# A change to a kernel

A Trainium2 kernel in raw Bass. Each change is traced through the code before it is run; then its result is given, and at the end why.

## The inputs

From the reference program:

~~~python
D_MODEL = 1024
BATCH = 1
SEQ = 256
DEPTH = 2
GRID_W = 64
CTX_LEN = 256
N_MIXERS = 2
GLA_HEADS = 4
GLA_DK = D_MODEL // 2
GLA_DV = D_MODEL
GLA_DK_HEAD = GLA_DK // GLA_HEADS
GLA_DV_HEAD = GLA_DV // GLA_HEADS
GLA_LOW_RANK = 16
GLA_GATE_NORM = 16.0
GLA_CHUNK = 64
ROPE_BASE = 10000.0
NA_HEADS = 16
NA_HEAD_DIM = D_MODEL // NA_HEADS
NA_KH = 8
NA_KW = 16
D_FF = 2816
CONV_W = 3
EPS = 1e-6
DEPTH_2 = 1
N_META = 16
D_MIX = D_MODEL
D_HYENA = D_MIX // 2
D_HGRN = D_MIX - D_HYENA
HYENA_ORDER = 2
SHORT_CONV = 3
FILTER_EMB = 33
FILTER_BANDS = (FILTER_EMB - 1) // 2
FILTER_HIDDEN = 64
DECAY_TARGET = 1e-2
FAST_DECAY_PCT = 0.3
SLOW_DECAY_PCT = 1.5
HGRN_HEAD_DIM = 128
HGRN_HEADS = D_HGRN // HGRN_HEAD_DIM
CHUNK = 64
N_GROUPS = 8
EXPERTS_PER_GROUP = 8
N_EXPERTS = N_GROUPS * EXPERTS_PER_GROUP
TOP_K = 2
D_EXPERT = D_MODEL // 2
MOE_BLOCK = 128
D_HYENA_PROJ = (HYENA_ORDER + 1) * D_HYENA
D_HGRN_PROJ = 5 * D_HGRN
D_IN_PROJ = D_HYENA_PROJ + D_HGRN_PROJ
def setup_inputs(seed=0):
    out = dict(first_inputs(seed))
    for name, value in second_inputs(seed + 1).items():
        if name != "x":
            out[name + "_2"] = value
    return out
def setup_inputs(seed=0):
    import zlib
    import numpy as np
    out = dict(_drawn_inputs(seed))
    spreads = {}
    factors = {'norm1_g': 3.395,
     'norm2_g': 3.411,
     'ffn_conv_b': 3.646,
     'gla_a_b': 3.18,
     'gla_norm_g': 5.121,
     'na_rpb': 7.567,
     'conv_b_2': 2.674,
     'filt_freq_2': 6.135,
     'hyena_norm_2': 5.34,
     'lb_fwd_2': 8.0,
     'lb_bwd_2': 8.0,
     'hgrn_norm_2': 6.954,
     'norm_mix_2': 3.166,
     'norm_ffn_2': 4.088,
     'norm_final_2': 5.642}
    for name, (base, spread) in spreads.items():
        noise = np.random.default_rng([zlib.crc32(name.encode()), seed]).standard_normal(out[name].shape)
        drawn = base * np.exp(spread * noise) if base else spread * noise
        out[name] = __import__('jax').numpy.asarray(drawn.astype(out[name].dtype))
    for name, factor in factors.items():
        out[name] = (out[name] * factor).astype(out[name].dtype)
    return out
~~~

## The kernel

This version passes the check below. Parts that the changes do not touch are left out, as marked.

~~~python
from contextlib import ExitStack
import numpy as np
import concourse.bass as bass
from concourse import mybir
F32 = mybir.dt.float32
F32R = mybir.dt.float32r
I32 = mybir.dt.int32
U32 = mybir.dt.uint32
ALU = mybir.AluOpType
ACT = mybir.ActivationFunctionType
AX_X = mybir.AxisListType.X
P = 128
D = 1024
DC = D // P
# ... lines 15 to 18 left out
HEADS = 4
CH = 64
# ... lines 21 to 26 left out
HY = 512
HC = HY // P
EMB, HID = 33, 64
NE, NG, EPG = 64, 8, 8
DE = 512
# ... lines 32 to 34 left out
GE = P // 32
NGRP = NE // GE
EXTRA = (2 * NT - 1) // WIN
MIDDLE = NGRP // 2
KEY = 512
NSLOT = 8
# ... lines 41 to 50 left out
DFT_N = 512 + TAIL_M
COLS = [("c2", 2 * DC), ("n1", 2 * DC), ("n2", 2 * DC), ("fin", DC), ("ada_b2", 2 * 96),
        ("fcw", 2 * 3 * FC), ("fcb", 2 * FC), ("gab", 2 * HEADS), ("gng", 2),
        ("cw2", 3 * 12), ("cb2", 12), ("skip", 2 * HC), ("hyn", HC), ("lb", 16), ("hgn", HEADS),
# ... lines 55 to 63 left out
KR = {"desc": (0, 8), "eio": (8, NE), "iota": (8 + NE, P)}
KR_N = 8 + NE + P
ADA_N = 6 * D // 512
# ... lines 67 to 69 left out
def first_block_slabs():
    out = []
    def add(kind, layer, index, kc, w, free, slot, after=None):
        out.append((kind, layer, index, kc, w, free, slot, after))
    def wide(kind, slots, frees, order=None):
        for s, f in enumerate(frees):
            add(kind, 0, order[s] if order else s, DC, 512, f, slots[s])
    for g in range(ADA_EARLY):
        add("ada_w", 0, g, DC, 512, ("ada_mm", g + 1), g)
    wide("gla_w_in", [0, 1, 2, 3, 0, 1], [("gla_qk_mm", 4), ("gla_qk_mm", 8), ("gla_v_mm", 8), ("gla_v_mm", 16), ("gla_r_mm", 8), ("gla_r_mm", 16)])
    for g in range(ADA_EARLY, 2 * ADA_N):
        i = g - ADA_EARLY
        add("ada_w", g // ADA_N, g % ADA_N, DC, 512, ("ada_mm", g + 1), i % 3, ("gla_r_mm", 16) if i == 2 else None)
    wide("gla_w_out", [2, 0], [("proj_mm", 4), ("proj_mm", 8)])
    turn = [0]
    def slot():
        turn[0] += 1
        return (1, 3, 2, 0)[(turn[0] - 1) % 4]
    def ffn(l):
        for j in range(FC // 2):
            add("ffn_w_in", l, j, DC, 512, ("ffn_in_mm", 44 * l + 4 * j + 4), slot(), ("gla_y_tr", HEADS) if l == 0 and j == 1 else None)
        for m in range(DC):
            add("ffn_w_out", l, m, FC, P, ("ffn_out_mm", 8 * l + m + 1), slot())
    def cycled(kind, frees, order=None):
        wide(kind, [slot() for _ in frees], frees, order)
    ffn(0)
    cycled("na_w_qkv", [("na_q_mm", 4), ("na_q_mm", 8), ("na_k_mm", 4), ("na_k_mm", 8), ("na_v_mm", 8), ("na_v_mm", 16)])
    cycled("na_w_out", [("proj_mm", 12), ("proj_mm", 16)])
    ffn(1)
    cycled("w_in_2", [("hy_mm", 4), ("hy_mm", 8), ("hy_mm", 12), ("hg_mm", 4), ("hg_mm", 8), ("hg_mm", 12), ("hg_v_mm", 6), ("hg_v_mm", 10)],
           [0, 1, 2, 4, 5, 3, 6, 7])
    cycled("w_out_2", [("proj_mm", 19), ("proj_mm", 20)])
    return out
def build(nc, d, out):
    ctx = ExitStack()
    with ctx:
        def sb(name, shape, dt=F32):
            return ctx.enter_context(nc.sbuf_tensor("s_" + name, shape, dt))
        def sb_both(name, shape):
            with nc.sbuf_tensor("s_" + name, shape, F32) as plain:
                pass
            return plain, sb(name + "_r", shape, F32R)
        class Sems(dict):
            def __missing__(self, name):
                self[name] = ctx.enter_context(nc.semaphore(name))
                return self[name]
# ... lines 116 to 122 stand in the diff
        rstd = sb("rstd", [P, TT])
        cols = sb("cols", [P, NCOL])
        ka = sb("ka", [P, KA_N])
        ones = sb("ones", [P, 4, P])
        one1 = sb("one1", [P, P])
        eps = sb("eps", [P, 1])
        g12 = sb("g12", [P, DC])
        meta = ones[:, 1, :].rearrange("p (c n) -> p c n", n=N_META)
        meta_sq = ones[:, 2, :].rearrange("p (c n) -> p c n", n=N_META)
        mod = sb("mod", [P, 2, 48, 2])
        modA = sb("modA", [P, 2, 2, DC, 2])
        AW = (nc.sbuf_bytes_remaining // 4 if not callable(nc.sbuf_bytes_remaining) else nc.sbuf_bytes_remaining() // 4) - 64
        arena, arena_r = sb_both("arena", [P, AW])
        def carve(start=0, tensor=None, limit=None):
            at = [start]
            flat = arena if tensor is None else tensor
            def take(*shape):
# ... lines 140 to 142 left out
                assert at[0] <= (limit or AW), (at[0], AW)
# ... lines 144 to 159 left out
        g_qk, g_v = t(8, TT), t(4, D)
# ... lines 161 to 168 left out
        assert t.at[0] + DC * 48 <= AW
# ... lines 170 to 172 left out
        g_w_hi = [tr(DC, 256) for _ in range(2)] + [ring_r[2][:, 2048 * k:2048 * k + 2048].rearrange("p (c n) -> p c n", n=256) for k in range(2)]
# ... lines 174 to 176 left out
        g_r = ring[3][:, :].rearrange("p (t n) -> p t n", n=D)
# ... lines 178 to 189 left out
        assert f_at + DC * TT <= w_at and f_at - 4 * TT + (FC - DC) * TT <= w_at - 320
# ... lines 191 to 207 left out
        n_q, n_k, n_v, n_bias, n_s01 = t(DC, NT), t(DC, TT), t(4, D), t(4, TT), t(2, TT)
        assert t.at[0] <= f_at
# ... lines 210 to 212 left out
        assert t.at[0] <= w_at
# ... lines 214 to 216 left out
        hflat = hT[:, :, :].rearrange("p a b -> p (a b)")
        xflat = xT[:, :, :].rearrange("p a b -> p (a b)")
        zT = xflat[:, 0:DC * NT].rearrange("p (a b) -> p a b", b=NT)
        h2T = hflat[:, 0:DC * T2].rearrange("p (a b) -> p a b", b=T2)
        w_dft = xflat[:, DC * T2:DC * T2 + 3 * DFT_N].rearrange("p (a b) -> p a b", b=DFT_N)
        w_inv = hflat[:, DC * T2:DC * T2 + 5 * T2].rearrange("p (a b) -> p a b", b=T2)
# ... lines 223 to 225 left out
        q_q, q_k, q_lf, q_g, q_v = t(HEADS, T2), t(2 * HEADS, T2), t(2 * HEADS, T2), t(2, HY), t(3, HY)
# ... lines 227 to 229 left out
        assert t.at[0] <= q_at + DC * T2
# ... lines 231 to 235 left out
        assert t0.at[0] <= DC * T2
        f_a, f_h, f_z, f_w12, f_k = t(T2), t(T2), t(T2), t(2, HID), t(T2)
        assert t.at[0] <= w_at
# ... lines 239 to 246 left out
        u_tok, yf = t(3, HY), t(6, HY)
        t = carve()
        r_lg, r_t1, r_t2 = t(2, NG + NE), t(2, NE), t(2, NE)
        r_sm, r_oh, r_M = t(20, 2), t(6, 16), t(3, 2, NE)
        r_cnt, r_key, r_gate, r_kg, r_kx = t(7, NE), t(2, 2), t(2, 2), t(2, 2), t(2, 2)
        r_off, r_tab, r_cur, r_T = t(EXTRA), t(EXTRA + 1), t(1), t(4, P)
        assert t.at[0] <= DC * T2
        t = carve(DC * T2)
        z_tok, r_h2 = t(2, D), t(2, D)
        e_xw, y_at = t(2, DC, P), t.at[0]
        y_g = t(2, D)
# ... lines 258 to 261 left out
        slot_at = [t.at[0], t.at[0] + 4096]
        t = carve(t.at[0] + 2 * 4096)
        kr, wr, gains = t(KR_N), t(DC, NG + NE), t(2, D)
        def slot(n):
            return ring[n][:, :]
        slabs = first_block_slabs()
        place, place_r, landed, free, owner, count = [], [], [], [], {}, {}
        slot_of = [x[6] for x in slabs]
        for n, (_, _, _, kc, w, f, s, after) in enumerate(slabs):
            count[s] = count.get(s, 0) + 16
            place.append(slot(s)[:, 0:kc * w].rearrange("p (c n) -> p c n", n=w))
            place_r.append(ring_r[s][:, 0:kc * w].rearrange("p (c n) -> p c n", n=w))
            landed.append((f"slab_in{s}", count[s]))
            free.append(after or owner.get(s))
            owner[s] = f
        FIRST = {}
        n = 0
        for name, k in (("ada", ADA_EARLY), ("gla", 6), ("ada_late", 2 * ADA_N - ADA_EARLY), ("gla_out", 2), ("ffn0", FC // 2), ("ffn0_out", DC),
                        ("na", 6), ("na_out", 2), ("ffn1", FC // 2), ("ffn1_out", DC), ("in2", 8), ("out2", 2)):
            FIRST[name] = n
            n += k
        assert n == len(slabs)
        def in_slab(l, j):
            return FIRST[f"ffn{l}"] + j
        def ada_slab(g):
            return FIRST["ada"] + g if g < ADA_EARLY else FIRST["ada_late"] + g - ADA_EARLY
        spec_slab, out2_slab = FIRST["in2"] + 6, FIRST["out2"]
        spec_ring, out2_ring = [slot_of[spec_slab + i] for i in range(2)], [slot_of[out2_slab + i] for i in range(2)]
# ... lines 290 to 301 stand in the diff
        GLA_AHEAD = 5
        g_scan = kg[:, KG["scan"][0]:KG["scan"][0] + TT]
        G_ORDER = [[4, 5, 6, 7, 0, 1, 2, 3], [7, 6, 5, 4, 3, 2, 1, 0]]
        def g_u(i, c):
            return pb[2 + c % 2][:, 256 * (i % 4 // 2):256 * (i % 4 // 2) + 256]
        def block32(x, late):
            return x.rearrange("p (c n) -> p c n", n=CH)[:, :, CH // 2 * late:CH // 2 * late + CH // 2]
        A_CONV = 2 * FC
        H_TILES = [(N_META, 128), (N_META + 128, 128), (0, N_META)]
        A_CUM, A_DECAY, A_DECAYED, A_ATT, A_KD, A_U, A_STATE, A_O, A_EV, A_GATE = 8, 56, 32, 8, 8, 16, 56, 4, 24, 16
        H_U = [{0: (4, 1), 1: (5, 0), 2: (4, 2)}, {2: (4, 3), 3: (5, 1), 1: (5, 2)}]
        H_FROM = [{0: 0, 1: 1, 2: 2, 3: 3}, {2: 4, 1: 5, 0: 6}]
        HY_BANKS = [((0, 1, 2), ((3, 4), (5, 6), (3, 4)), (0, 1, 2, 7)), ((4, 5, 6), ((0, 1), (2, 3), (0, 1)), (4, 5, 6, 7))]
        def main1(x):
            return x[:, N_META:T2]
        def main(x):
            return x[:, :, N_META:T2]
        norms = {}
# ... lines 320 to 323 left out
            norms[name] = (seen[0], seen[1])
            seen[0] += chunks
            seen[1] += 1
        norm_plan("n1_0", DC)
        for name in ("n2_0", "n1_1", "n2_1", "fin"):
            norm_plan(name, DC)
        norm_plan("hyena", HC)
        def sq_sum(name):
            o = AW - W_HALF if name in ("n2_0", "n2_1") else AW - W_OUT - TT
            return arena[:, o:o + TT]
        @block.sync
        def _(sp):
            sp.dma_start(xT[:, :, :], d["xT"].rearrange("p (c t) -> p c t", t=TT)).then_inc(S["xT_in"], 16)
            for n in range(len(slabs)):
                if free[n]:
                    sp.wait_ge(S[free[n][0]], free[n][1])
                if n == out2_slab:
# ... lines 341 to 356 stand in the diff
            n_extra = sp.value_load(table[0:1, EXTRA:EXTRA + 1], min_val=0, max_val=EXTRA)
            with sp.Fori(0, EXTRA) as j:
                with sp.If(j < n_extra):
                    e = sp.value_load(table[0:1, bass.ds(j, 1)], min_val=0, max_val=NE - 1)
# ... lines 361 to 371 stand in the diff
            sp.wait_ge(S["stored"], 32)
        @block.gpsimd
        def _(pool):
            for i, n in ((0, 1024), (3, 512)):
                pool.memset(ones[:, i, :], 1.0 / n).then_inc(S["ones_set"], 1)
            pool.memset(one1[:, :], 1.0).then_inc(S["ones_set"], 1)
            pool.memset(ada_sc, 0.0).then_inc(S["zeroed"], 1)
            pool.memset(eps[:, :], EPS).then_inc(S["ones_set"], 1)
            for hd in range(8):
                h, p = hd // 2, hd % 2
                for i, (x, y) in enumerate(((g_e3[:, two(h, p), :], g_qk[:, h, :]), (g_tm[:, p, :], g_qk[:, 4 + h, :]))):
                    pool.wait_ge(S["decay"], 7 * hd + 5 + i)
                    pool.tensor_tensor(x, x, y, ALU.mult).then_inc(S["late_decayed"], 1)
            def add_squares(name, T):
                q0, _ = norms[name]
                total = sq_sum(name)[:, 0:T]
                for c in range(1, DC - 1):
# ... lines 389 to 431 left out
            pool.wait_ge(S["o_mm"], A_O + HEADS)
# ... lines 433 to 436 left out
        def _(pe):
# ... lines 438 to 498 left out
            def project(slab, src, T, ahead, per, norm):
                for m in range(DC):
# ... lines 501 to 503 left out
                    for c in range(DC):
                        last = mm(pb[m % 4][:, 0:T], w[:, c, 128 * (m % 4):128 * (m % 4) + 128], src(c),
                                  start=c == 0, stop=c == DC - 1)
                    last.then_inc(S["proj_mm"], 1)
# ... lines 508 to 594 left out
            def scan_scores(hd):
# ... lines 596 to 603 left out
                for c in range(8):
                    src, to = CH * c + CH // 2 * dr, CH * c + CH // 2 * (1 - dr)
                    last = mm(pb[0][src % P:src % P + CH // 2, to:to + CH // 2], g_dk[:, p, src:src + CH // 2], g_dm[:, p, to:to + CH // 2],
# ... lines 607 to 615 left out
            def scan_updates(hd, part):
                h, dr = hd // 2, hd % 2
                if part == 0:
                    pe.wait_ge(S["kd_cp"], hd + 1)
                if hd or part:
                    pe.wait_ge(S["state"], 7 * hd + 4 * part)
                for i in range(4 * part, 4 + 3 * part):
# ... lines 623 to 626 left out
            def scan_out(h):
# ... lines 628 to 631 left out
                for tt in range(4):
# ... lines 633 to 635 left out
                    for i, (c, dr) in enumerate(terms):
# ... lines 637 to 640 left out
            def y_turn(h):
                pe.wait_ge(S["gate_y"], 4 * h + 4)
# ... lines 643 to 666 left out
            for m in range(GLA_AHEAD):
# ... lines 668 to 673 left out
                if m == 2:
                    y_turn(HEADS - 1)
            pe.wait_ge(S["gla_y_ev"], 2 * HEADS)
            for m in range(DC):
# ... lines 678 to 683 left out
                last.then_inc(S["proj_mm"], 1)
# ... lines 685 to 690 left out
            for part, (name, T) in enumerate((("na_q", NT), ("na_k", TT))):
                for u in range(8):
                    k = 4 * part + u // 2
# ... lines 694 to 697 left out
                    elif part:
                        pe.wait_ge(S["na_q_ev"], u + 5)
                    for c in range(DC):
                        if part + u == 0:
# ... lines 702 to 724 left out
            for k in range(8, 12):
                wh, wl = w_half[k % 3], half(place_r[FIRST["na"] + k // 2], k % 2)
                pe.wait_ge(S["w_lo"], W_GLA + W_FFN + k + 1)
                for u in range(4):
                    if k == 8:
                        pe.wait_ge(S["na_k_ev"], u + 5)
                    elif k == 10:
# ... lines 732 to 760 left out
            def in2(slab, units, name, ev, prev, ahead=0):
# ... lines 762 to 773 left out
                for u in range(first, units):
# ... lines 775 to 779 left out
                    elif prev:
# ... lines 781 to 793 left out
            for k in range(12, 16):
                wh, wl = w_half[k % 3], half(place_r[FIRST["in2"] + k // 2], k % 2)
                pe.wait_ge(S["w_lo"], W_IN2 + k + 1)
                for u, (t0, m) in enumerate(H_TILES if k < 14 else H_TILES[:2]):
# ... lines 798 to 802 left out
            def head_scores(h):
# ... lines 804 to 807 left out
                late = CH // 2
                for dr in range(2):
                    for tt in range(2):
                        o, t0 = P * (2 * dr + tt), P * tt
                        x = late * (1 - dr)
                        mm(pb[2][:, o:o + P].rearrange("p (c n) -> p c n", n=CH)[:, :, x:x + late], e2[:, dr, t0:t0 + P],
                           tg[:, dr, t0:t0 + P].rearrange("p (c n) -> p c n", n=CH)[:, :, x:x + late], start=True, stop=True)
                        for c in range(2):
                            r0 = CH * c + late * dr
                            last = mm(pb[2][r0:r0 + late, o + r0:o + r0 + late], e2[:, dr, t0 + r0:t0 + r0 + late], tg[:, dr, t0 + r0:t0 + r0 + late],
# ... lines 818 to 836 left out
            def head_out(h):
# ... lines 838 to 841 left out
                if h >= 2:
                    pe.wait_ge(S["gate_y"], A_GATE + 2 * (h - 1))
                for tt in range(2):
# ... lines 845 to 848 left out
                    for i, (c, dr, st) in enumerate(terms):
# ... lines 850 to 853 left out
            def filter_rows(g):
# ... lines 855 to 857 left out
                for b, src in enumerate((f_h, f_hn)):
                    if g % 3 < 2:
                        last = mm(pb[b][:, :], src[:, t0:t0 + n], fw[:, od, :], start=True, stop=True)
                    else:
                        for r in range(4):
                            last = mm(pb[b][32 * r:32 * r + 32, :], src[:, LATE_T:T2], fw[:, od, :], start=True, stop=True, skip_group_check=True)
# ... lines 864 to 867 left out
            def spectrum(g):
# ... lines 869 to 874 left out
                for a, kt in enumerate(order):
# ... lines 876 to 880 left out
                    else:
                        for ri, src in enumerate((f_hs, f_hd)):
# ... lines 883 to 885 left out
                            last = mm(bank[32 * ri:32 * ri + m, :], w_dft[rows, kt, 512 + 32 * ri:512 + 32 * ri + m], src[rows, od, kt, :],
# ... lines 887 to 921 left out
            for h in range(HEADS):
                pe.wait_ge(S["gate_y"], A_GATE + 2 * HEADS)
# ... lines 924 to 928 left out
            for od in range(2):
                turn_b, dft_b, inv_b = HY_BANKS[od]
                for c in range(HC):
                    if od:
                        pe.wait_ge(S["hy_z"], c + 1)
                    for i in range(2):
                        last = pe.transpose(pb[turn_b[i]][:, 128 * c:128 * c + 128], hy_u[:, c, P * i:P * i + P], ident)
                        if c == HC - 1:
# ... lines 937 to 940 left out
                    if c == HC - 1:
                        last.then_inc(S["u_tr"], 1)
                FOUR = [(0, 0), (0, 1), (1, 0), (1, 1)]
                def late_tokens():
                    if not od:
                        pe.wait_ge(S["kd_cp"], A_KD + HEADS + 2)
                    for r, (i, ri) in enumerate(FOUR):
                        mm(pb[dft_b[i][ri]][:, :], dft_w(2 * ri + i, 2, r0=32 * r), u_tok[32 * r:32 * r + 32, 2, :], start=True, stop=False,
                           skip_group_check=True)
                def transform(i):
                    if i == 2:
                        pe.wait_ge(S["yf"], 3 * od + 1)
# ... lines 953 to 960 left out
                def back(i):
                    pe.wait_ge(S["yf"], 3 * od + i + 1)
                    m, tiles = (TAIL_M, (4,)) if i == 2 else (P, (i, 2 + i))
                    for c in range(HC):
                        if c == HC - 1 and i == 0 and not od:
                            pe.wait_ge(S["kd_cp"], A_KD + 2 * HEADS)
                        for n in tiles:
                            last = mm(pb[inv_b[c]][:, 0:T2], yf[0:m, n, 128 * c:128 * c + 128], w_inv[0:m, n, :], start=n == 0, stop=n == 4)
                        if i == 2:
                            last.then_inc(S["idft_mm"], 1)
# ... lines 971 to 980 left out
            def residual_and_scan(b):
# ... lines 982 to 985 left out
                last.then_inc(S["z_mm"], 1)
# ... lines 987 to 989 left out
            norm_sum("hyena", HC, 3, T2, 512)
# ... lines 991 to 994 left out
            pe.wait_ge(S["hyena_y"], HC)
            for b, (i, hf) in enumerate(TH):
# ... lines 997 to 999 left out
                last.then_inc(S["proj_mm"], 1)
            for b, (i, hf) in enumerate(TH):
                pe.wait_ge(S["h2_set"], i + 6)
                for c in range(4):
                    last = pe.transpose(pb[4 + b][:, P * c:P * c + P], r_h2[:, i, 512 * hf + P * c:512 * hf + P * c + P], ident)
                last.then_inc(S["h2_tr"], 1)
            pe.wait_ge(S["route_in"], 48)
            pe.wait_ge(S["h2T_act"], 2)
            pe.wait_ge(S["h2T_dve"], 2)
            for i in range(2):
                for c in range(DC):
                    last = mm(pb[0][:, 72 * i:72 * i + 72], r_h2T[:, c, P * i:P * i + P], wr[:, c, :], start=c == 0, stop=c == DC - 1)
            last.then_inc(S["h2_tr"], 1)
            pe.wait_ge(S["route_M"], 1)
            mm(pb[1][:, 0:64], striu, r_M[:, 2, 0, :], start=True, stop=True)
            for j in range(2):
                mm(pb[1][:, 64:128], one1[:, :] if j == 0 else striu, r_M[:, 2, j, :], start=j == 0, stop=j == 1)
# ... lines 1017 to 1026 stand in the diff
                        last = mm(pb[6 + hf][:, P * c:P * c + n], r_h2[:, i, 512 * hf + P * c:512 * hf + P * c + P], r_S[:, buf, i, 0:n],
                                  start=i == 0, stop=i == 1, skip_group_check=True)
                return last
            def sgt_turn(buf, n):
                for i in range(2):
                    last = pe.transpose(pb[5][0:n, P * i:P * i + P], r_Sg[:, buf, i, 0:n], ident)
                return last
            def gate_up(b, x, w):
                for c in range(DC):
                    for q in range(4):
                        last = mm(pb[b][32 * q:32 * q + 32, 0:256], x[:, c, :], w[q // 2][:, c, 256 * (q % 2):256 * (q % 2) + 256],
                                  start=c == 0, stop=c == DC - 1, skip_group_check=True)
                return last
            def hid_turn(b):
                for a in range(2):
                    last = pe.transpose(pb[2][:, 64 * a:64 * a + 64], e_hid[0:64, b, P * a:P * a + P], ident[0:64, 0:64])
                return last
            def down(b, w):
                for a in range(2):
                    for half_ in range(2):
                        for q in range(4):
                            last = mm(pb[3 + b][32 * q:32 * q + 32, 0:256], e_hT[:, b, 64 * a + 32 * half_:64 * a + 32 * half_ + 32],
                                      w[:, 2 * half_ + a, 256 * q:256 * q + 256], start=a + half_ == 0, stop=a + half_ == 2, skip_group_check=True)
                return last
# ... lines 1051 to 1060 left out
                if g >= 2:
                    pe.wait_ge(S["z_add"], 4 * (g - 1))
                sgt_turn(g % 2, P).then_inc(S["sgt_mm"], 1)
            def combine(g):
                pe.wait_ge(S["y_act"], 2 * GE * (g + 1))
                pe.wait_ge(S["y_dve"], 2 * GE * (g + 1))
                pe.wait_ge(S["sgt_cp"], min(g + 2, NGRP))
                for k in range(4):
                    if k == 0 and g >= 1:
                        pe.wait_ge(S["z_add"], 4 * g)
                    if k == 3:
                        pe.wait_ge(S["z_add"], 4 * g + 1)
                    combine_mm(g % 2, k, P).then_inc(S["comb_mm"], 1)
            def expert(e):
                g, j, b = e // GE, e % GE, e % 2
                if j == 0:
                    pe.wait_ge(S["xw_cp0"], g + 1)
# ... lines 1078 to 1084 stand in the diff
                if j in (1, 2) and g + 1 < NGRP:
                    gather(g + 1, j - 1)
                if j == 3 and g + 1 < NGRP:
# ... lines 1088 to 1094 stand in the diff
                    pe.wait_ge(S["y_dve"], 2 * (e - 1))
                down(b, w).then_inc(S["down_mm"], 1)
            gather(0, 0)
            gather(0, 1)
            slots_turned(0)
            for e in range(GE * MIDDLE):
                expert(e)
            combine(MIDDLE - 1)
            pe.wait_ge(S["tables"], 1)
            n_extra = pe.value_load(r_tab.bitcast(I32)[0:1, EXTRA:EXTRA + 1], min_val=0, max_val=EXTRA)
            with pe.Fori(0, EXTRA) as j:
                with pe.If(j < n_extra):
                    pe.wait_ge(S["z_add"], 4 * MIDDLE)
                    pe.wait_ge(S["xw_cp1"], MIDDLE + 1)
                    pe.wait_ge(S["sgt_cp"], MIDDLE + 1)
                    pe.wait_ge(S["x_dve"], 7 * j + X_SET)
                    gather_mm(1, 0, WIN)
# ... lines 1112 to 1125 stand in the diff
                            pe.wait_ge(S["x_dve"], 7 * j + X_Z)
                        combine_mm(1, k, WIN).then_inc(S["x_pe"], 1)
                    pe.wait_ge(S["x_done"], j + 2)
            for e in range(GE * MIDDLE, NE):
                expert(e)
            combine(NGRP - 1)
        @block.scalar
        def _(act):
            table = [None]
            TABLE_OF = {ACT.Exp: LOG_EXP, ACT.Ln: LOG_EXP, ACT.Silu: ACT.Silu, ACT.Sigmoid: ACT.Sigmoid, ACT.Sin: ACT.Sin}
            def tables(name):
                if table[0] != name:
                    act.preload_act_table_set(LOG_EXP) if name == LOG_EXP else act.preload_act_table(name)
                    table[0] = name
            def A(out, in_, func, **kw):
                if func in TABLE_OF:
                    tables(TABLE_OF[func])
                return act.activation(out, in_, func, **kw)
# ... lines 1144 to 1162 left out
            def copies(n, mmsem, evsem, bank, dst, func=ACT.Copy, scale=None, ahead=0):
                for u in range(n):
# ... lines 1165 to 1167 left out
                    A(o, b, func, **({} if scale is None else {"scale": scale(u)})).then_inc(S[evsem], 1)
            def copy(mmsem, count, evsem, bank, dst, func=ACT.Copy, **kw):
                act.wait_ge(S[mmsem], count)
# ... lines 1171 to 1180 left out
            def squares(name, chunks, src, made=None):
                q0, _ = norms[name]
                for c in range(chunks):
                    square(q0, c, src(c), made)
# ... lines 1185 to 1215 left out
            def half_hi(k, slab, done, before=None):
# ... lines 1217 to 1220 left out
                elif before:
                    act.wait_ge(S[before[0]], before[1])
# ... lines 1223 to 1263 left out
            act.wait_ge(S["xT_in"], 16)
# ... lines 1265 to 1270 left out
            def gla_w_in_hi(k):
# ... lines 1272 to 1275 left out
                elif k >= 2:
# ... lines 1277 to 1295 left out
            def gate_log(hd):
# ... lines 1297 to 1301 left out
                A(e2, pb[4][:, :], ACT.Abs, bias=col("gab", HEADS * dr + h)).then_inc(S["gl_act"], 1)
# ... lines 1303 to 1366 left out
            y_turned(HEADS - 1)
# ... lines 1368 to 1519 left out
            for h in range(HEADS):
                act.wait_ge(S["kd_tr"], A_KD + HEADS + 2 * (h // 2) + 2)
                o = 256 * (h % 2)
                A(y_cat[:, HC + h, N_META:T2], pb[6 + h // 2][:, o:o + 256], ACT.Copy, scale=col("hgn", h)).then_inc(S["kd_cp"], 1)
# ... lines 1524 to 1531 left out
            squares("hyena", HC, lambda c: hy_u[:, c, :], ("hy_z", HC, 1))
            root_factor("hyena", HC, 3, T2)
# ... lines 1534 to 1543 left out
            A(n_rstd[:, 0, :], n_rstd[:, 0, :], ACT.Ln, bias=eps[:, 0:1], scale=1.0 / D).then_inc(S["n_act"], 1)
# ... lines 1545 to 1557 left out
            def gathered(g):
                act.wait_ge(S["xw_mm"], 2 * g + 1)
                A(e_xw[:, g % 2, 0:4, :], pb[6][:, :].rearrange("p (c n) -> p c n", n=P), ACT.Copy).then_inc(S["xw_cp0"], 1)
# ... lines 1561 to 1565 left out
            def expert(e):
                g, j, b = e // GE, e % GE, e % 2
                act.wait_ge(S["gu_mm"], e + 1)
# ... lines 1569 to 1576 left out
                if e >= 2:
                    act.wait_ge(S["down_mm"], e - 1)
                hidden_turned(b).then_inc(S["hT_cp"], 1)
                act.wait_ge(S["down_mm"], e + 1)
# ... lines 1581 to 1587 left out
            for e in range(GE * MIDDLE):
                expert(e)
            act.wait_ge(S["tables"], 1)
            n_extra = act.value_load(r_tab.bitcast(I32)[0:1, EXTRA:EXTRA + 1], min_val=0, max_val=EXTRA)
            with act.Fori(0, EXTRA) as j:
                with act.If(j < n_extra):
                    act.wait_ge(S["x_pe"], 8 * j + X_GU)
                    silu(1).then_inc(S["x_act"], 1)
                    act.wait_ge(S["x_pe"], 8 * j + X_TURN)
                    hidden_turned(1).then_inc(S["x_act"], 1)
            for e in range(GE * MIDDLE, NE):
                expert(e)
            tables(LOG_EXP)
            for i in range(2):
# ... lines 1602 to 1604 left out
                A(n_rstd[:, 1, i:i + 1], n_acc[:, 1, i:i + 1], ACT.Ln, bias=eps[:, 0:1], scale=1.0 / D).then_inc(S["n_act"], 1)
# ... lines 1606 to 1611 left out
        def _(dve):
# ... lines 1613 to 1639 left out
            def norm_plain(name, T, chunks, dst, src, gain, done):
                rsq(name, T)
                for c in range(chunks):
                    STT(out=dst(c), in0=src(c), scalar=gain(c), in1=rstd[:, 0:T], op0=ALU.mult, op1=ALU.mult).then_inc(S[done], 1)
                dve.wait_ge(S[done], chunks)
                dve.sem_inc(S["norm_done"], 1)
            def residual(m, mmsem, done, bank, T, l, part, ahead=0):
                dve.wait_ge(S[mmsem], ahead + m + 1)
                for hf in range(T // NT):
                    v = xT[:, m, NT * hf:NT * hf + NT]
                    STT(out=v, in0=pb[bank][:, NT * hf:NT * hf + NT], scalar=mod[:, l, 8 * part + m, hf:hf + 1], in1=v,
                        op0=ALU.mult, op1=ALU.add).then_inc(S[done], 1)
            def taps(dst, src, w0, w2, halves, done):
                n = dst.shape[1] // halves
                dv = dst.rearrange("p (a n) -> p a n", n=n)
                sv = src.rearrange("p (a n) -> p a n", n=n)
# ... lines 1656 to 1739 left out
            def gate_min(hd):
# ... lines 1741 to 1745 left out
                TS(tm, pb[4][:, :], col("gab", HEADS * dr + h), 0.0, ALU.add, ALU.min).then_inc(S["gl_min"], 1)
# ... lines 1747 to 1752 left out
            def cumulate(hd):
                dr, p = hd % 2, hd % 2
                src = gate_min(hd)
# ... lines 1756 to 1758 left out
                step(dve.tensor_tensor_scan(tb, g_scan, src, 0.0, ALU.mult, ALU.add))
# ... lines 1760 to 1766 left out
                if dr == 1:
                    step(TTn(v(tm), at(tb, CH - 1), v(tb), ALU.subtract))
                    step(TTn(tb, tm, src, ALU.add))
# ... lines 1770 to 1772 left out
            def decayed(hd):
                h, dr, p = hd // 2, hd % 2, hd % 2
                q, k = g_qk[:, h, :], g_qk[:, 4 + h, :]
                for i, (b, x) in enumerate(((g_e2[:, p, :], k), (g_tg[:, p, :], q), (block32(g_dk[:, p, :], dr), block32(k, dr)),
# ... lines 1777 to 1795 left out
            def late_columns(b):
                k, (l, s) = ADA_BATCH[b], divmod(ADA_AT[b], ADA_N)
# ... lines 1798 to 1800 left out
            def states(hd):
# ... lines 1802 to 1804 left out
                for i, c in enumerate(od[:-1]):
# ... lines 1806 to 1817 left out
            def gated(h):
                dve.wait_ge(S["gla_r_ev"], 8)
                dve.wait_ge(S["o_ev"], 6 * h + 6)
                for tt in range(4):
                    y, o = g_r[:, tt, 256 * h:256 * h + 256], 256 * (tt % 2)
                    STT(out=y, in0=pb[6 + tt // 2][:, o:o + 256], scalar=g_n[:, 4 * (h % 2) + tt:4 * (h % 2) + tt + 1], in1=y, op0=ALU.mult, op1=ALU.mult)\
                        .then_inc(S["gate_y"], 1)
# ... lines 1825 to 1853 left out
            gated(HEADS - 1)
# ... lines 1855 to 1861 left out
            for m in range(DC):
                residual(m, "proj_mm", "proj_x", m % GLA_AHEAD, TT, 0, 2)
# ... lines 1864 to 1896 left out
            for m in range(DC):
                residual(m, "proj_mm", "proj_x", m % 4, NT, 1, 2, DC)
# ... lines 1899 to 1956 left out
            def head_cumulate(h):
                tb, tm, tg, e2, e3, qe3 = q_set[h % 2]
                src = q_lf[:, 2 * h:2 * h + 2, :]
# ... lines 1960 to 1963 left out
                step(dve.tensor_tensor_scan(tb.rearrange("p a b -> p (a b)"), q_scan, src.rearrange("p a b -> p (a b)"), 0.0, ALU.mult, ALU.add))
                b0, b1, m0, m1 = tb[:, 0, N_META:T2], tb[:, 1, N_META:T2], tm[:, 0, N_META:T2], tm[:, 1, N_META:T2]
                step(TTn(halves64(m1), at64(b1, CH - 1), halves64(b1), ALU.subtract))
                step(TTn(b1, m1, src[:, 1, N_META:T2], ALU.add))
# ... lines 1968 to 1972 left out
            def head_decayed(h):
# ... lines 1974 to 1977 left out
                for i, (o, a, b) in enumerate(((e2, e2, main(k)), (tg, tg, q), (qe3, e3, q), (main(tm), main(tm), main(k)),
# ... lines 1979 to 2009 left out
            def head_gated(h):
                dve.wait_ge(S["o_ev"], A_EV + 4 * h + 4)
                for tt in range(2):
                    y = q_g[:, tt, P * h:P * h + P]
                    STT(out=y, in0=pb[6 + h % 2][:, P * tt:P * tt + P], scalar=q_n[:, 2 * h + tt:2 * h + tt + 1], in1=y, op0=ALU.mult, op1=ALU.mult)\
                        .then_inc(S["gate_y"], 1)
# ... lines 2016 to 2056 left out
            for od in range(2):
                for i in range(3):
                    m = TAIL_F if i == 2 else P
                    dve.wait_ge(S["dft_mm"], 3 * od + i + 1)
                    if od + i:
                        dve.wait_ge(S["yf"], 3 * od + i)
                    if od == 0 and i == 0:
                        dve.wait_ge(S["spec_ev"], 10)
                        step(dve.memset(yf[0:TAIL_M, 4, :], 0.0))
                    if od == 1 and i == 0:
                        dve.wait_ge(S["idft_mm"], HC)
                    b = HY_BANKS[od][1][i]
                    if i < 2:
                        ur, ui = [pb[x][:, :] for x in b]
                        hr, hi = spec[od][:, i, :], spec[od][:, 2 + i, :]
                        yr, yi = yf[:, i, :], yf[:, 2 + i, :]
                    else:
                        (ur, ui), (hr, hi), (yr, yi) = [(x[0:m, :], x[32:32 + m, :]) for x in (pb[b[0]], spec[od][:, 4, :], yf[:, 4, :])]
# ... lines 2075 to 2080 left out
                    TTn(yi, t0_, t1_, ALU.add).then_inc(S["yf"], 1)
                for c in range(HC):
                    dve.wait_ge(S["idft_mm"], HC * od + c + 1)
# ... lines 2084 to 2086 left out
                    step(STT(out=v, in0=v, scalar=col("skip", HC * od + c), in1=pb[HY_BANKS[od][2][c]][:, 0:T2], op0=ALU.mult, op1=ALU.add))
                    TTn(v, v, hy_u[:, 4 * (od + 1) + c, :], ALU.mult).then_inc(S["hy_z"], 1)
            dve.wait_ge(S["hy_z"], 2 * HC)
            norm_plain("hyena", T2, HC, lambda c: y_cat[:, c, :], lambda c: hy_u[:, c, :], lambda c: col("hyn", c), "hyena_y")
            for b in range(4):
                i, hf = b // 2, b % 2
                dve.wait_ge(S["proj_mm"], 2 * DC + b + 1)
# ... lines 2094 to 2104 left out
            step(dve.tensor_copy(r_lg, pb[0][:, 0:144].rearrange("p (t e) -> p t e", e=NG + NE)))
# ... lines 2106 to 2150 left out
            eio, iota = kr[:, 8:8 + NE], kr[:, 8 + NE:8 + NE + P]
            step(TTn(r_t2, pb[1][:, 0:128].rearrange("p (t e) -> p t e", e=NE), eio.unsqueeze(1).to_broadcast([P, 2, NE]), ALU.add))
# ... lines 2153 to 2156 left out
            step(dve.tensor_copy(cnt, pb[1][:, 128:128 + NE]))
# ... lines 2158 to 2169 left out
            def chosen(g):
                if g >= 1:
                    dve.wait_ge(S["S_set"], 2 * g)
                step(TS(r_kg, r_key, -float(KEY * GE * g), None, ALU.add))
# ... lines 2174 to 2178 left out
            def gathered(g):
                dve.wait_ge(S["xw_mm"], 2 * g + 2)
                dve.tensor_copy(e_xw[:, g % 2, 4:8, :], pb[7][:, :].rearrange("p (c n) -> p c n", n=P)).then_inc(S["xw_cp1"], 1)
# ... lines 2182 to 2193 left out
            def extra_tables():
# ... lines 2195 to 2198 left out
                step(dve.tensor_tensor_scan(incl, one1[:, 0:NE], ex, 0.0, ALU.mult, ALU.add))
                step(dve.tensor_copy(r_tab.bitcast(I32)[:, EXTRA:EXTRA + 1], incl[:, NE - 1:NE]))
# ... lines 2201 to 2213 left out
            def expert(e):
                g, j, b = e // GE, e % GE, e % 2
# ... lines 2216 to 2219 left out
                if j == 0:
                    if g >= 1 and g != MIDDLE:
# ... lines 2222 to 2226 left out
                dve.wait_ge(S["down_mm"], e + 1)
# ... lines 2228 to 2233 left out
            for e in range(GE * MIDDLE):
# ... lines 2235 to 2241 left out
            added(MIDDLE - 1)
            n_extra = dve.value_load(r_tab.bitcast(I32)[0:1, EXTRA:EXTRA + 1], min_val=0, max_val=EXTRA)
            with dve.Fori(0, EXTRA) as j:
                with dve.If(j < n_extra):
                    dve.wait_ge(S["x_done"], j + 1)
                    dve.wait_ge(S["z_add"], 4 * MIDDLE)
                    dve.tensor_copy(r_cur, r_off[:, bass.ds(j, 1)]).then_inc(S["x_dve"], 1)
# ... lines 2249 to 2259 left out
                    dve.wait_ge(S["x_pe"], 8 * j + X_GATHER)
                    for hf in range(2):
                        dve.tensor_copy(e_xw[:, 1, 4 * hf:4 * hf + 4, 0:WIN], pb[6 + hf][:, :].rearrange("p (c n) -> p c n", n=P)[:, :, 0:WIN])
# ... lines 2263 to 2265 left out
                    dve.wait_ge(S["x_pe"], 8 * j + X_DOWN)
# ... lines 2267 to 2269 left out
                    for k in range(4):
                        dve.wait_ge(S["x_pe"], 8 * j + X_DOWN + k + 1)
# ... lines 2272 to 2277 left out
            for e in range(GE * MIDDLE, NE):
# ... lines 2279 to 2284 left out
def channel_columns(i):
# ... lines 2286 to 2293 left out
    return np.ascontiguousarray(np.concatenate([c(parts[n], HID if n in ("fb1", "fb2", "ffr") else P) for n, _ in COLS]).T)
# ... lines 2295 to 2303 left out
def constants():
# ... lines 2305 to 2308 left out
    k_a = np.concatenate([np.eye(P, dtype=f)] + masks + [(p[:, None] < p[None, :]).astype(f)], 1)
# ... lines 2310 to 2321 left out
    k_g = np.concatenate([perm, np.cos(ang).astype(f), np.sin(ang).astype(f), scan], 1)
# ... lines 2323 to 2326 left out
    scan2 = np.concatenate([scan2, scan2] + causal, 1)
    th = 2 * np.pi * ((np.arange(T2)[:, None] * np.arange(NF)[None, :]) % NFFT) / NFFT
    re, im = np.cos(th), -np.sin(th)
    dft = np.concatenate([re[:, 0:128], im[:, 0:128], re[:, 128:256], im[:, 128:256], re[:, 256:], np.zeros((T2, 32 - TAIL_F)), im[:, 256:]], 1).astype(f)
    late = np.zeros((4, 32, DFT_N), f)
    late[:, 32 - (T2 - 256):] = dft[256:]
    dft = np.concatenate([dft[:256], late.reshape(P, DFT_N)], 0)
# ... lines 2334 to 2336 left out
    idft = np.concatenate([re[:256], im[:256], re[256:], np.zeros((32 - TAIL_F, T2)), im[256:]], 0).astype(f)
# ... lines 2338 to 2340 left out
    z = np.concatenate([t[:, None], np.cos(a2), -np.sin(a2)], 1).astype(f)
# ... lines 2342 to 2345 left out
    k_r = np.concatenate([np.tile(np.arange(8, 0, -1, dtype=f), (P, 1)), np.tile(KEY * np.arange(NE, dtype=f), (P, 1)),
# ... lines 2347 to 2349 left out
_EXPERT = ["w_gate_2", "w_up_2", "w_down_2"]
def by_partition(w):
    e, k, n = w.shape
    return w.reshape(e, k // P, P, n).transpose(0, 2, 1, 3).reshape(e, P, k // P * n)
def slab_array(i):
    out = np.zeros((len(first_block_slabs()), P, 4096), np.float32)
    for n, (kind, layer, index, kc, w, _, _, _) in enumerate(first_block_slabs()):
        m = np.asarray(i[kind][layer], np.float32)
        if kind == "ffn_w_in":
            m = np.concatenate([m[:, 256 * index:256 * index + 256], m[:, D_FF + 256 * index:D_FF + 256 * index + 256]], 1)
        else:
            m = m[:, w * index:w * index + w]
        out[n, :, 0:kc * w] = m.reshape(kc, P, w).transpose(1, 0, 2).reshape(P, kc * w)
    return out
def kernel(**inputs):
    import concourse.bacc as bacc
    from concourse.bass_utils import run_bass_kernel_spmd as run
    i = {k: np.asarray(v) for k, v in inputs.items()}
    a = dict(constants())
    a["xT"] = by_partition(np.concatenate([i["x"][0], i["ctx"][0]]).T[None])[0]
    a["slabs"] = slab_array(i)
    w1 = np.asarray(i["gla_a_w1"][0], np.float32)
    a["gla_aw1"] = by_partition(np.concatenate([w1[0], np.zeros_like(w1[0]), w1[1]], 1)[None])[0]
    a["metaT"] = i["meta_tokens_2"].T
    a["cols"] = channel_columns(i)
    a["k_gains"] = np.tile(np.stack([i["norm_ffn_2"][0], i["norm_final_2"]])[None], (P, 1, 1))
    a["na_bias"] = bias_windows(i["na_rpb"][0])
# ... lines 2377 to 2384 stand in the diff
    out = nc.dram_tensor("out_y", (NT, D), F32, kind="ExternalOutput").ap()
    build(nc, handles, out)
    r = run(nc, [arrays], core_ids=[0])
    return np.asarray(r.results[0]["out_y"])[None]
~~~

## The check

Each version is built for the chip and then run in the instruction-level simulator with its race detector on. The run must end, and the outputs must be finite and agree with the reference within bounds. A version can fail by a data race, a semaphore race, a deadlock, NaN or inf, wrong values, a read of memory that it has not written, or a refusal by the build. The simulator fills memory that was never written with NaN and refuses most reads of bytes that still belong to an earlier tile.

## Change 1, to the kernel above

~~~diff
--- before.py
+++ after.py
@@ -116,7 +116,10 @@
         S = Sems()
         pb = [ctx.enter_context(nc.psum_tensor(f"bank{i}", [P, 512], F32)) for i in range(8)]
         NRING = 4
-        ring, ring_r = zip(*[sb_both(f"ring{k}", [P, 4096]) for k in range(NRING)])
+        ring_pair, ring_pair_r = zip(*[sb_both(f"ring{i}", [P, 2 * 4096]) for i in range(NRING // 2)])
+        at_ring = {x[6]: (i // 2, 4096 * (i % 2)) for i, x in enumerate(first_block_slabs()[-NRING:])}
+        assert sorted(at_ring) == list(range(NRING))
+        ring, ring_r = [[a[at_ring[n][0]][:, at_ring[n][1]:at_ring[n][1] + 4096] for n in range(NRING)] for a in (ring_pair, ring_pair_r)]
         xT, xT_r = sb_both("xT", [P, DC, TT])
         hT, hT_r = sb_both("hT", [P, DC, TT])
         sq = sb("sq", [P, 2, TT])
@@ -290,12 +293,11 @@
         spec = [ring[r][:, 0:6 * HY].rearrange("p (a b) -> p a b", b=HY) for r in spec_ring]
         hy_tmp = ring[spec_ring[0]][:, 6 * HY:8 * HY].rearrange("p (a b) -> p a b", b=HY)
         f_hs, f_hd = [ring[r][:, 0:6 * HY].rearrange("p (o a b) -> p o a b", o=2, b=HY) for r in out2_ring]
-        e_slot = [arena[:, slot_at[0]:slot_at[0] + 4096], arena[:, slot_at[1]:slot_at[1] + 4096], ring[spec_ring[0]][:, :], hflat,
-                  ring[spec_ring[1]][:, :], xflat, ring[out2_ring[0]][:, :], ring[out2_ring[1]][:, :]]
-        first_free = [("gate_y", 6 * HEADS), ("gate_y", 6 * HEADS), ("yf", 6), ("idft_mm", 2 * HC), ("idft_mm", 2 * HC), ("z_mm", 4),
-                      ("proj_mm", 19), ("proj_mm", 20)]
-        e_ring = {2: spec_ring[0], 4: spec_ring[1], 6: out2_ring[0], 7: out2_ring[1]}
-        e_in = [(f"slab_in{e_ring[i]}", count[e_ring[i]]) if i in e_ring else (f"expert_in{i}", 0) for i in range(NSLOT)]
+        assert slot_at[1] == slot_at[0] + 4096
+        e_both = [arena[:, slot_at[0]:slot_at[0] + 8192], ring_pair[0][:, :], None, ring_pair[1][:, :]]
+        e_pair = [(xflat, hflat) if a is None else (a[:, 0:4096], a[:, 4096:8192]) for a in e_both]
+        LOADS = 3 * NE // 2
+        first_free = [("gate_y", 6 * HEADS), ("idft_mm", 2 * HC), ("z_mm", 4), ("proj_mm", 20)]
         sems = S
         block = ctx.enter_context(nc.Block())
         G_SCALE = 1.0 / GATE_NORM
@@ -341,16 +343,20 @@
                     sp.wait_ge(S["spec_mm"], 10)
                 kc, w = slabs[n][3:5]
                 sp.dma_start(place[n], d["slabs"][n, :, 0:kc * w].rearrange("p (c n) -> p c n", n=w)).then_inc(S[landed[n][0]], 16)
-            weights = (d["w_gate_2"], d["w_up_2"], d["w_down_2"])
             def load(n):
-                if n < NSLOT:
+                p, part = divmod(n, 3)
+                if n < 4:
                     sp.wait_ge(S[first_free[n][0]], first_free[n][1])
-                elif (n - NSLOT) % 3 < 2:
-                    sp.wait_ge(S["gu_mm"], (n - NSLOT) // 3 + 1)
                 else:
-                    sp.wait_ge(S["down_mm"], (n - NSLOT) // 3 + 1)
-                sp.dma_start(e_slot[n % NSLOT], weights[n % 3][n // 3, :, :]).then_inc(S[e_in[n % NSLOT][0]], 16)
-            for n in range(3 * GE * MIDDLE):
+                    q, r = divmod(n - 4, 3)
+                    sp.wait_ge(S["gu_mm" if r < 2 else "down_mm"], 2 * q + r + 1 if r < 2 else 2 * q + 2)
+                src = d["w_gu"][2 * p + part, :, :] if part < 2 else d["w_dd"][p, :, :]
+                if e_both[n % 4] is not None and n < LOADS - 1:
+                    sp.dma_start(e_both[n % 4], src).then_inc(S[f"expert_in{n % 4}"], 16)
+                else:
+                    for a in range(2):
+                        sp.dma_start(e_pair[n % 4][a], src[:, 4096 * a:4096 * a + 4096]).then_inc(S[f"expert_in{n % 4}"], 16)
+            for n in range(LOADS // 2):
                 load(n)
             sp.wait_ge(S["tables"], 1)
             table = r_tab.bitcast(I32)
@@ -361,11 +367,11 @@
                     sp.wait_ge(S["gu_mm"], GE * MIDDLE)
                     sp.wait_ge(S["down_mm"], GE * MIDDLE)
                     sp.wait_ge(S["x_done"], j + 1)
-                    for part in range(3):
-                        v = weights[part][bass.ds(e, 1), :, :].rearrange("o p n -> p (o n)")
-                        sp.dma_start(e_slot[part], v).then_inc(S["x_in"], 16)
+                    sp.dma_start(e_both[0], d["w_gu"][bass.ds(e, 1), :, :].rearrange("o p n -> p (o n)")).then_inc(S["x_in"], 16)
+                    v = d["w_dd"].rearrange("g p (h n) -> g h p n", h=2)[bass.ds((e >> 1).with_bounds(min_val=0, max_val=NE // 2 - 1), 1), bass.ds(e & 1, 1), :, :].rearrange("a b p n -> p (a b n)")
+                    sp.dma_start(e_pair[1][0], v).then_inc(S["x_in"], 16)
             sp.wait_ge(S["x_done"], n_extra + 1)
-            for n in range(3 * GE * MIDDLE, 3 * NE):
+            for n in range(LOADS // 2, LOADS):
                 load(n)
             sp.wait_ge(S["out_set"], 1)
             sp.dma_start(out[0:P, :], r_h2[:, 0, :]).then_inc(S["stored"], 16)
@@ -1017,10 +1023,11 @@
             for j in range(2):
                 last = mm(pb[1][:, 128:192], one1[:, :], r_M[:, 2, j, :], start=j == 0, stop=j == 1)
             last.then_inc(S["h2_tr"], 1)
-            def arrived(n):
-                name, before = e_in[n % NSLOT]
-                pe.wait_ge(S[name], before + 16 * (n // NSLOT + 1))
-                return e_slot[n % NSLOT]
+            def arrived(n, late=0):
+                pe.wait_ge(S[f"expert_in{n % 4}"], (32 if e_both[n % 4] is None else 16) * (n // 4 + 1) + 16 * late)
+                return e_pair[n % 4]
+            def gate_up_of(pair):
+                return [w.rearrange("p (c n) -> p c n", n=DE) for w in pair]
             def gather_mm(buf, hf, n):
                 for c in range(4):
                     for i in range(2):
@@ -1078,7 +1085,7 @@
                     pe.wait_ge(S["xw_cp1"], g + 1)
                 if e >= 2:
                     pe.wait_ge(S["hid"], e - 1)
-                gate_up(b, e_xw[:, g % 2, :, 32 * j:32 * j + 32], [arrived(3 * e + part).rearrange("p (c n) -> p c n", n=DE) for part in range(2)])\
+                gate_up(b, e_xw[:, g % 2, :, 32 * j:32 * j + 32], gate_up_of(arrived(3 * (e // 2) + e % 2)))\
                     .then_inc(S["gu_mm"], 1)
                 if j == 0 and g >= 1 and g != MIDDLE:
                     combine(g - 1)
@@ -1088,7 +1095,7 @@
                     slots_turned(g + 1)
                 pe.wait_ge(S["hid"], e + 1)
                 hid_turn(b).then_inc(S["hid_tr"], 1)
-                w = arrived(3 * e + 2).rearrange("p (c n) -> p c n", n=D)
+                w = arrived(3 * (e // 2) + 2, int(e == NE - 1))[e % 2].rearrange("p (c n) -> p c n", n=D)
                 pe.wait_ge(S["hT_cp"], e + 1)
                 if e >= 2:
                     pe.wait_ge(S["y_act"], 2 * (e - 1))
@@ -1112,14 +1119,14 @@
                     gather_mm(1, 1, WIN)
                     sgt_turn(1, WIN).then_inc(S["x_pe"], 1)
                     pe.wait_ge(S["x_dve"], 7 * j + X_XW)
-                    pe.wait_ge(S["x_in"], 48 * j + 48)
-                    gate_up(1, e_xw[:, 1, :, 0:32], [e_slot[part].rearrange("p (c n) -> p c n", n=DE) for part in range(2)]).then_inc(S["x_pe"], 1)
+                    pe.wait_ge(S["x_in"], 32 * j + 32)
+                    gate_up(1, e_xw[:, 1, :, 0:32], gate_up_of(e_pair[0])).then_inc(S["x_pe"], 1)
                     pe.wait_ge(S["x_dve"], 7 * j + X_HID)
                     for a in range(2):
                         last = mm(pb[2][:, 64 * a:64 * a + 64], e_hid[0:64, 1, P * a:P * a + P], ident[0:64, 0:64], start=True, stop=True)
                     last.then_inc(S["x_pe"], 1)
                     pe.wait_ge(S["x_act"], 2 * j + 2)
-                    down(1, e_slot[2].rearrange("p (c n) -> p c n", n=D)).then_inc(S["x_pe"], 1)
+                    down(1, e_pair[1][0].rearrange("p (c n) -> p c n", n=D)).then_inc(S["x_pe"], 1)
                     pe.wait_ge(S["x_dve"], 7 * j + X_Y)
                     for k in range(4):
                         if k == 3:
@@ -2377,8 +2384,9 @@
     a["w_route"] = np.concatenate([i["w_router_group_2"][0], i["w_router_expert_2"][0].reshape(D, NE)], 1)
     for n in _FIRST:
         a[n] = i[n][0]
-    for n in _EXPERT:
-        a[n] = by_partition(i[n][0])
+    gate, up, down = (by_partition(i[n][0]) for n in _EXPERT)
+    a["w_gu"] = np.concatenate([gate, up], 2)
+    a["w_dd"] = np.concatenate([down[0::2], down[1::2]], 2)
     nc = bacc.Bacc("TRN2", target_bir_lowering=False, num_devices=1)
     arrays = {f"in_{n}": np.ascontiguousarray(v) for n, v in a.items()}
     handles = {n: nc.dram_tensor(f"in_{n}", arrays[f"in_{n}"].shape, F32, kind="ExternalInput").ap() for n in a}
~~~

### Trace

1. Hunks in order.
- Ring allocation: four `[P, 4096]` tensors become two `[P, 8192]` tensors; `ring` and `ring_r` become slices placed by the last four slab slots.
- Slots: `e_slot` (8) becomes `e_both`/`e_pair` (4); `LOADS`, `first_free` and the arrival semaphores change, with the `slab_in` continuation counts replaced by `expert_in0..3`.
- SP `load`: 8192-wide transfers from `w_gu` and `w_dd`, with slot 2 and the last load split in two.
- SP extras: two DMAs per turn on `x_in` instead of three.
- PE: `arrived(n, late)`, `gate_up_of`, expert indices, `x_in` threshold 32 per turn.
- Host: `w_gu`, `w_dd` concatenated.

2. Do the ring slices cover the four rings? The last four slabs are in2 numbers 6 and 7 and the two out2 slabs. `slot()` cycles `(1, 3, 2, 0)`, so four consecutive slots are distinct and the assert holds. Thus `ring_pair[0]` holds `spec_ring[0]` and `spec_ring[1]`, and `ring_pair[1]` holds the out2 rings. Bytes are unchanged: 2 x 8192 x 4 equals 4 x 4096 x 4 per partition. Uses such as `ring[3][:, :]` and `ring_r[2][:, 2048 * k:...]` index a two-dimensional view and stay in range.

3. Do the first four loads write only dead bytes?
- Load 0 covers both arena slots, `slot_at[1] == slot_at[0] + 4096`, after `gate_y` 24. Both old slots used that threshold.
- Load 1 covers both spec rings after `idft_mm` 8. The old thresholds were `yf` 6 and `idft_mm` 8. PE does `pe.wait_ge(S["yf"], 3 * od + i + 1)`, which is 6 at od 1, i 2, before the increments that reach 8, so `yf` 6 is implied.
- Load 2 covers xflat (old `z_mm` 4) and hflat (old `idft_mm` 8). SP has already passed `idft_mm` 8 at load 1, so both hold.
- Load 3 covers the out2 rings after `proj_mm` 20, which implies 19. The widths of xflat and hflat are 8 x 512 = 4096, which is legal.

4. Recycling, n >= 4: is the freed load the one awaited? n - 4 = 3q + r.
- n=4: q=0, r=0, `gu_mm` 1, expert 0's gate/up.
- n=5: r=1, `gu_mm` 2.
- n=6: r=2, `down_mm` 2, both down halves of pair 0.
- n=47: 43 = 3*14+1, `gu_mm` 30, expert 29.
- n=95: 91 = 3*30+1, `gu_mm` 62, expert 61.

Each matches the PE use `3 * (e // 2) + e % 2` or `3 * (e // 2) + 2`.

5. Can PE and SP wait on each other? Pair p needs loads up to 3p+2. Those need frees of 3p-4 (`down_mm` 2p-2), 3p-3 (`gu_mm` 2p-1) and 3p-2 (`gu_mm` 2p), all from earlier experts. No cycle. At the middle, 48 loads serve experts 0 to 31 exactly, GE*MIDDLE = 32.

6. Extras. SP waits for `gu_mm` 32 and `down_mm` 32, so slots 0 and 1 are idle, and `x_done` j+1 covers repeated turns. Two DMAs give 32 per turn and PE waits `32 * j + 32`, the complete total, before either use. `w_dd` is viewed as g, h, p, n; e >> 1 picks the pair and e & 1 the half, and host order `down[0::2], down[1::2]` agrees. The view merges size-one dims with n, the pattern that `o p n -> p (o n)` had. Whether `e & 1` carries its own bounds into `bass.ds` is not shown; its value is 0 or 1, in range.

7. Host shapes. gate and up are `[64, P, 4096]`, joined to 8192; first half gate, second half up, as `w[q // 2]` expects. `w_dd` is `[32, P, 8192]`, even expert in the first half, and `[e % 2]` selects it. `handles` takes every key of `a`, so both names exist.

8. Arrival counts for ordinary loads. Slots 0, 1 and 3 get +16 per load. PE waits 16 * (n // 4 + 1): n=0 gives 16, n=3 gives 16, n=44 gives 192. Slot 2 issues two DMAs per load, and PE waits 32 * (n // 4 + 1): n=2 gives 32, n=6 gives 64. Only the full total of both is awaited, so mixed completions do no harm there. The next load into a slot is issued only after its data was used, so increments of successive loads do not mix either.

9. The last load, n=95. Slot 95 % 4 = 3 and `n < LOADS - 1` is false, so the else branch issues two DMAs back to back, both `.then_inc(S["expert_in3"], 16)`. Before them slot 3 had loads 3, 7, ..., 91, which is 23 loads, or 368. Afterwards the total is 400.
For e=62, `arrived(95, 0)` waits for 16 * 24 = 384. For e=63, late=1 waits for 400. Is 384 proof that `e_pair[3][0]` has landed? Nothing stands between the two DMAs on SP, and both are in flight together. The Trainium skill's DMA page states that completion is not FIFO per issuing engine. It also says that when two in-flight DMAs share a semaphore, a threshold for the first can be filled by early increments of the second. Eight increments from each half give 384 with half 0 incomplete. `down` of expert 62 may then read bytes still being written.

10. Does another wait close this? Before this `down`, PE waits on `hid` 63, `hT_cp` 63, `y_act` and `y_dve`; none follows from the DMA. SP does nothing between the halves. Nothing orders the first half's completion before the read, and the wait at 384 can be met by different increments. The same wait leaves the memory access unordered, but the ambiguous wait is its cause.

11. Weighing. The slot maps, free thresholds, recycling and extras close. The remaining fault is the split last load: a partial threshold on a semaphore fed by two unordered DMAs, present on every run because e=62 always reaches it. A checker that takes one queue's DMAs as completing in order would let it through; the stated hardware order does not support that. The forecast is a semaphore race on `expert_in3` at expert 62, with a smaller chance of a pass or of it being named a data race.

Verdict before the run: it fails with a semaphore race (chance of passing: 27 in 100).

### Result

The version failed with a semaphore race.

~~~text
SemaphoreRace: PE (I-13400) waits for semaphore $124 expert_in3 >= 384, which can be met by SP (I-503) (incremented it to 384) and also by SP (I-504) (incremented it to 400): on hardware the wait may pass after either.
~~~

## Trying a fix

Step 9 found this: SP's I-503 and I-504 are the halves of load 95, raising `expert_in3` to 384 and 400, and PE's 384 wait serves expert 62. The second half needs its own semaphore, awaited only by expert 63; waiting for 400 earlier would discard the split's purpose.

~~~diff
--- before.py
+++ after.py
@@ -356,5 +356,6 @@
                 else:
                     for a in range(2):
-                        sp.dma_start(e_pair[n % 4][a], src[:, 4096 * a:4096 * a + 4096]).then_inc(S[f"expert_in{n % 4}"], 16)
+                        sp.dma_start(e_pair[n % 4][a], src[:, 4096 * a:4096 * a + 4096])\
+                            .then_inc(S["expert_last" if a == 1 and n == LOADS - 1 else f"expert_in{n % 4}"], 16)
             for n in range(LOADS // 2):
                 load(n)
@@ -1025,5 +1026,7 @@
             last.then_inc(S["h2_tr"], 1)
             def arrived(n, late=0):
-                pe.wait_ge(S[f"expert_in{n % 4}"], (32 if e_both[n % 4] is None else 16) * (n // 4 + 1) + 16 * late)
+                pe.wait_ge(S[f"expert_in{n % 4}"], (32 if e_both[n % 4] is None else 16) * (n // 4 + 1))
+                if late:
+                    pe.wait_ge(S["expert_last"], 16)
                 return e_pair[n % 4]
             def gate_up_of(pair):
~~~

`expert_in3` now ends at 384, so expert 62's wait counts the first half in full. Expert 63 also waits for 16 on `expert_last`, which only the second half raises. Slot 2 still awaits both halves, 32 per load. One more semaphore is needed. A hidden fault in the extras or a left-out line remains the main risk. Chance of passing: 88 in 100.

The patched version passed the check.

The run shows that the check finds no semaphore or data race in what it ran and that one more semaphore fits; the patched version was not run on a chip. The patch cures the fault: 384 now counts the first half alone. It keeps the split, so expert 62 may still start its `down` before the second half lands, and costs one semaphore. The pass does not show whether the extras ran.

## Why change 1 failed

The deciding rule is that a wait for a partial total does not prove that one particular DMA has landed while another DMA can raise the same semaphore with increments ordered neither after the wait nor after the increments that the wait counts. The Trainium skill's DMA page supports it: the engines of a DMA finish independently, so early increments of a later DMA can fill the count of an earlier one. By that page a chip could be harmed too: the `down` of expert 62 could read stale weights (not run). In the passing kernel each ordinary expert load was one DMA, and a slot's next load waited until the previous one had been consumed.

The trace in hindsight. The forecast was right, and steps 9 and 10 decided it. The free thresholds of step 4 also hold at the end of the run: n = 95 gives `gu_mm` 62.

Step 6 left open whether `e & 1` carries its bounds; the patched version keeps that line and passes, so the build accepts it. The same pass supports the closings on slot maps and recycling in the simulator only; for the extras it does so only if `n_extra` was above 0, which is not shown. Step 11's doubt about a checker that trusts one queue's order is settled for this wait: here this checker does not.

To carry over. When two DMAs can raise one semaphore, check each wait for less than their sum: it proves that a particular one has landed only if the other's increments are ordered after the wait or after the increments that the wait counts. Otherwise wait for the full sum, or give each DMA its own semaphore.
